# A change to a kernel

A Trainium2 kernel in raw Bass. Each change is traced through the code before it is run; then its result is given, and at the end why.

## The inputs

From the reference program:

~~~python
D_MODEL = 1024
BATCH = 1
SEQ = 256
DEPTH = 2
DEC_BATCH = 1
DEC_SEQ = 256
PAST_LEN = 128
GRID_W = 64
D_FF = 2816
N_EVEN = (DEPTH + 1) // 2
N_ODD = DEPTH // 2
EPS = 1e-6
POOL_WIDTH = D_MODEL // 2
POOL_GROUPS = 4
POOL_GROUP_W = POOL_WIDTH // POOL_GROUPS
POOL_WINDOWS = (2, 4, 8, 16)
HYENA_WIDTH = D_MODEL // 2
HYENA_BANDS = 16
HYENA_EMB = 1 + 2 * HYENA_BANDS
HYENA_FILTER_HIDDEN = 64
HYENA_SHORT = 3
HYENA_MOD_SHIFT = 0.05
HYENA_DECAY_TARGET = 1e-2
HYENA_FAST_DECAY_PCT = 0.3
HYENA_SLOW_DECAY_PCT = 1.5
AB_IN = POOL_WIDTH + 3 * HYENA_WIDTH
AB_OUT = POOL_WIDTH + HYENA_WIDTH
N_HEADS = 16
HEAD_DIM = D_MODEL // N_HEADS
NA_MAX_ROWS = 8
NA_COLS = 16
kernel_name = "hybrid_pool_hyena_natten_encoder"
~~~

The reference program's inputs, by name, type and shape:

~~~text
x_prompt: float32 [1, 256, 1024]
x_sample: float32 [1, 256, 1024]
norm_g: float32 [2, 3, 1024]
ffn_w_gate: float32 [2, 2, 1024, 2816]
ffn_w_up: float32 [2, 2, 1024, 2816]
ffn_w_down: float32 [2, 2, 2816, 1024]
w_in_ab: float32 [1, 1024, 2048]
pool_w: float32 [1, 4, 128, 128]
pool_scale: float32 [1, 512]
short_w: float32 [1, 3, 1536]
short_b: float32 [1, 1536]
filt_w1: float32 [1, 33, 64]
filt_b1: float32 [1, 64]
filt_w2: float32 [1, 64, 64]
filt_b2: float32 [1, 64]
filt_w3: float32 [1, 64, 64]
filt_b3: float32 [1, 64]
filt_freq: float32 [1, 64]
filt_w_out: float32 [1, 64, 1024]
filt_deltas: float32 [1, 1024]
hyena_bias: float32 [1, 512]
w_out_ab: float32 [1, 1024, 1024]
w_qkv: float32 [1, 1024, 3072]
q_norm_g: float32 [1, 64]
k_norm_g: float32 [1, 64]
rpb: float32 [1, 16, 15, 31]
w_o: float32 [1, 1024, 1024]
~~~

## The kernel

This version passes the check below. Parts that the changes do not touch are left out, as marked.

~~~python
from contextlib import ExitStack
import numpy as np
import concourse.bass as bass
from concourse import mybir
F32 = mybir.dt.float32
F32R = mybir.dt.float32r
ACT = mybir.ActivationFunctionType
ALU = mybir.AluOpType
AX = mybir.AxisListType
P = 128
D = 1024
KD = D // P
FF = 2816
KF = FF // P
SEQ = 256
NSEQ = 2
TOK = NSEQ * SEQ
TT = TOK // P
EPS = 1e-6
HEADS = 16
HD = 64
PAIRS = HEADS // 2
GRID_W = 64
ROWS = SEQ // GRID_W
RPB_R, RPB_C = 15, 31
DR = 2 * ROWS - 1
NA_COLS = 16
WINDOWS = (2, 4, 8, 16)
HW = 512
KH = HW // P
EMB, HID = 33, 64
NFREQ = SEQ
PAD = 8
PROW = SEQ + 2 * PAD
MAGIC = 1.5 * 2.0 ** 23
TWO_PI = 2.0 * np.pi
PI_A = 6.28125
PI_B = float(np.float32(np.round((TWO_PI - PI_A) * 2.0 ** 21) / 2.0 ** 21))
PI_C = float(np.float32(TWO_PI - PI_A - PI_B))
SIN_MAX = 3.1415925
C_ID, C_HEAD, C_EPS, C_T, C_MASK, C_ALL = 0, 128, 130, 131, 133, 197
V_NORM, V_PSCALE, V_SW, V_SB, V_GQ, V_GK, V_B1, V_FREQ, V_ALL = 0, 48, 52, 88, 100, 101, 102, 105, 106
UNIT_CREDIT, EVAC_CREDIT, LOW_CREDIT = 2, 2, 3
SCORE_CREDIT, TURN_CREDIT, VALUE_CREDIT, OUT_CREDIT, COPY_CREDIT, STORE_CREDIT = 4, 2, 2, 1, 1, 16
class Phase:
    def __init__(self, name, iters, slots, ktiles, groups_at):
        self.name, self.iters, self.slots, self.kt, self.groups_at = name, iters, slots, ktiles, groups_at
        self.per = slots
        self.gper = len(groups_at)
    def unit(self, i, j):
        return self.unit0 + self.per * i + j
    def group(self, i, j):
        return self.group0 + self.gper * i + self.groups_at.index(j)
# ... lines 54 to 56 left out
    phases = [up(0), down(0), Phase("w_in", KH, 4, KD, [0, 1, 2, 3]), Phase("w_out", 2, 4, KD, [0, 1, 2, 3]),
              up(1), down(1), up(2), down(2), Phase("qkv", PAIRS, 3, KD, [0, 1, 2]),
              Phase("w_o", 2, 4, KD, [0, 1, 2, 3]), up(3), down(3)]
    unit, group, uses = 0, KD, [0] * 4
    for n, ph in enumerate(phases):
        ph.unit0, ph.group0, ph.uses0 = unit, group, list(uses)
# ... lines 63 to 66 left out
        ph.next = phases[n + 1] if n + 1 < len(phases) else None
    return phases
def build_trunk(nc, a, y_prompt, y_sample):
    phases = plan()
    by = {ph.name: ph for ph in phases}
    NEXT_NORM = {"down0": 1, "w_out": 2, "down1": 3, "down2": 4, "w_o": 5}
    NEXT_NORM["down1"] = 3
    NORM_OF = {"up0": 0, "w_in": 1, "up1": 2, "up2": 3, "qkv": 4, "up3": 5}
# ... lines 75 to 78 left out
    w_in = a["w_in_ab"].rearrange("o (k p) f -> (o p) k f", p=P)
    w_out = a["w_out_ab"].rearrange("o (k p) f -> (o p) k f", p=P)
    w_qkv = a["w_qkv"].rearrange("o (k p) f -> (o p) k f", p=P)
    w_o = a["w_o"].rearrange("o (k p) f -> (o p) k f", p=P)
    bias_dram = nc.dram_tensor("bias_by_column", [GRID_W, HEADS, DR * GRID_W], F32).ap()
    with ExitStack() as ctx:
        def sb(name, shape, dt=F32, where=ctx):
            return where.enter_context(nc.sbuf_tensor(name, shape, dt))
        def sem(name):
            return ctx.enter_context(nc.semaphore(name))
        x = sb("x", [P, KD, TOK])
        xh = sb("xh", [P, KD, TOK], F32R)
        xl = sb("xl", [P, KD, TOK], F32R)
        raw = [sb(f"raw{s}", [P, KF // 2, P]) for s in range(4)]
        wh = [sb(f"wh{s}", [P, KF // 2, P], F32R) for s in range(2)]
        wl = [sb(f"wl{s}", [P, KF // 2, P], F32R) for s in range(2)]
        rbc = sb("rbc", [P, TOK])
        sqacc = sb("sqacc", [P, TOK])
        sqtmp = sb("sqtmp", [P, 2, TOK])
# ... lines 98 to 100 left out
        cst = sb("cst", [P, C_ALL])
        vrow = sb("vrow", [V_ALL, P])
        vec = sb("vec", [P, V_ALL])
# ... lines 104 to 107 left out
        ident = cst[:, C_ID:C_ID + P]
        def region(rows):
            own = ExitStack()
            got = [sb(*r, where=own) for r in rows]
            own.close()
            return got
        hh, hl = region([("hh", [P, KF, TOK], F32R), ("hl", [P, KF, TOK], F32R)])
        (xrow,) = region([("xrow", [P, TT, D])])
        own = ExitStack()
        dft = sb("dft", [P, 2, 2, NFREQ], where=own)
        idft = sb("idft", [P, 4, SEQ], where=own)
        icnt = sb("icnt", [P, 4, SEQ], where=own)
        kf = sb("kf", [P, 2, 2, HW], where=own)
        x0 = sb("x0", [P, KH, TOK], where=own)
# ... lines 122 to 138 left out
            ("wh2", [P, KD, P], F32R), ("wl2", [P, KD, P], F32R), ("qt", [P, TOK]), ("kt", [P, TOK]), ("vt", [P, TOK]),
            ("sqq", [P, TOK]), ("sqk", [P, TOK]), ("vs", [P, TT, P]),
            ("qh", [P, TOK], F32R), ("ql", [P, TOK], F32R), ("kh", [P, TOK], F32R), ("kl", [P, TOK], F32R),
            ("braw", [P, 2, 6 * GRID_W]), ("bmask", [P, 2, 6 * GRID_W]), ("sc", [P, 4, 2, SEQ]), ("pt", [P, 2, 2, SEQ]),
            ("oh", [P, KD, TOK], F32R), ("ol", [P, KD, TOK], F32R), ("rsum", [P, 2, 2]), ("nmax", [P, 2, 2]),
            ("rqk", [P, 2, TT, 2]), ("kwide", [P, TT, P])])
        wh, wl = wh + [wh2], wl + [wl2]
        bank = [ctx.enter_context(nc.psum_tensor(f"bank{b}", [P, TOK], F32)) for b in range(8)]
        raw_in = [sem(f"raw_in{s}") for s in range(4)]
        const_in, vec_in, filt_in, out_in = sem("const_in"), sem("vec_in"), sem("filt_in"), sem("out_in")
        x_in = [sem(f"x_in{s}") for s in range(TT)]
        mix_in, toep_in, braw_in = sem("mix_in"), sem("toep_in"), sem("braw_in")
        high, low, unit_done, evac = sem("high"), sem("low"), sem("unit_done"), sem("evac")
        xh_done, xl_done, sq_done, acc_done = sem("xh_done"), sem("xl_done"), sem("sq_done"), sem("acc_done")
        mean_mm, std_done, rbc_done, mean_of_done = sem("mean_mm"), sem("std_done"), sem("rbc_done"), sem("mean_of_done")
        silu_done, h_done, hh_done, hl_done = sem("silu_done"), sem("h_done"), sem("hh_done"), sem("hl_done")
        vec_mm, vec_done, f_mm, f_step, f_sin = sem("vec_mm"), sem("vec_done"), sem("f_mm"), sem("f_step"), sem("f_sin")
        f_clamp, x_mm, pv_mm = sem("f_clamp"), sem("x_mm"), sem("pv_mm")
# ... lines 157 to 176 left out
        def settle(eng):
            eng.wait_ge(low, LOW_CREDIT)
        def unit_bank(ph, i, j):
            if ph.name == "qkv":
                return (0, 1, 2 if isinstance(i, int) and i == 0 else 0)[j]
            return j // 2 if ph.name.startswith("down") else j
        def unit_source(ph, i, j):
            if ph.name.startswith("up"):
                return (wu if j % 2 else wg)[ffn_of[ph.name], :, :, bass.ds((2 * i + j // 2) * P, P)]
            if ph.name.startswith("down"):
                return wd[ffn_of[ph.name], :, (j % 2) * (KF // 2):(j % 2 + 1) * (KF // 2),
                          bass.ds((2 * i + j // 2) * P, P)]
            if ph.name == "w_in":
                return w_in[:, :, bass.ds((3 - j) * HW + i * P, P)]
            if ph.name == "qkv":
                return w_qkv[:, :, bass.ds(j * D + i * P, P)]
            return (w_out if ph.name == "w_out" else w_o)[:, :, bass.ds((4 * i + j) * P, P)]
        @block.sync
        def _(sp):
            for n in range(4):
                half = slice(n // 2 * (D // 2), (n // 2 + 1) * (D // 2))
                sp.dma_start(xrow[:, n % 2 * 2:n % 2 * 2 + 2, half],
                             (a["x_sample"] if n % 2 else a["x_prompt"])[0].rearrange("(t p) c -> p t c", p=P)[:, :, half])\
                  .then_inc(x_in[n], 16)
            def load(ph, i):
                for j in range(ph.per):
                    sp.wait_ge(low, ph.unit(i, j) - 2 + LOW_CREDIT)
                    sp.dma_start(raw[j][:, 0:ph.kt, :], unit_source(ph, i, j)).then_inc(raw_in[j], 16)
            for ph in phases:
                if ph.name == "w_in":
                    for i in range(ph.iters):
                        load(ph, i)
                else:
                    with sp.Fori(0, ph.iters) as i:
                        load(ph, i)
        def early(ph, i, j):
            return ph.name == "w_o" and isinstance(i, int) and i == 0 and j == 2
        def split_place(ph, i, j):
            return (j if ph.name == "qkv" or early(ph, i, j) else j % 2), j
        def ahead(ph, i, j, last):
            if j + 2 < ph.per:
                return ph, i, j + 2
            if last:
                return (ph.next, 0, j + 2 - ph.per) if ph.next else (None, 0, 0)
            return ph, i + 1, j + 2 - ph.per
        def split_high(act, ph, i, j):
            if ph is None:
                return
            w, r = split_place(ph, i, j)
            act.wait_ge(raw_in[r], 16 * (ph.uses0[r] + 1 + i))
            back = 2 if early(ph, i, j) else 1
            act.wait_ge(unit_done, ph.unit(i, j) - back + UNIT_CREDIT)
            act.activation(wh[w][:, 0:ph.kt, :], raw[r][:, 0:ph.kt, :], ACT.Copy).then_inc(high, 1)
        def split_low(dve, ph, i, j):
            if ph is None:
                return
            w, r = split_place(ph, i, j)
            dve.wait_ge(high, ph.unit(i, j) + 1)
            dve.tensor_tensor(wl[w][:, 0:ph.kt, :], raw[r][:, 0:ph.kt, :], wh[w][:, 0:ph.kt, :].bitcast(F32),
                              ALU.subtract).then_inc(low, 1)
        def chunk_base(norm):
            return KD * norm
        def out_chunk(ph, i, j):
            return 2 * i + j // 2 if ph.name.startswith("down") else 4 * i + j
        def phase_loop(eng, ph, body, after_first=None, first=0):
            if after_first or ph.name in NORM_OF or ph.name == "w_o":
                body(0, False)
                if after_first:
                    after_first()
                first = 1
            if ph.iters - 1 > first:
                with eng.Fori(first, ph.iters - 1) as i:
                    body(i, False)
            body(ph.iters - 1, True)
        @block.scalar
        def _(act):
            col = lambda n: vec[:, bass.ds(n, 1)]
            act.dma_start(cst[:, :], a["c_small"]).then_inc(const_in, 16)
            act.dma_start(vrow[:, :], a["v_params"]).then_inc(vec_in, 16)
            act.dma_start(zT[:, :], a["c_z"]).then_inc(filt_in, 16)
            act.dma_start(fw1[:, :], a["filt_w1"][0]).then_inc(filt_in, 16)
            act.dma_start(fw2[:, :], a["filt_w2"][0]).then_inc(filt_in, 16)
            act.dma_start(fw3[:, :], a["filt_w3"][0]).then_inc(filt_in, 16)
            def residual(ph, i, j, norm):
                d = out_chunk(ph, i, j)
                act.wait_ge(evac, ph.group(i, j) + 1 + EVAC_CREDIT)
                settle(act)
                residual_parts(norm, d, j // 2 % 2 if ph.name.startswith("down") else j % 2)
            def residual_parts(norm, d, parity):
                act.activation(xh[:, bass.ds(d, 1), :], x[:, bass.ds(d, 1), :], ACT.Copy,
                               scale=col(V_NORM + norm * KD + d)).then_inc(xh_done, 1)
                act.activation(sqtmp[:, parity, :], x[:, bass.ds(d, 1), :], ACT.Square).then_inc(sq_done, 1)
            def norm_std(norm):
                act.wait_ge(mean_mm, norm + 1)
                act.activation(rbc[:, :], bank[7][:, :], ACT.Sqrt, bias=cst[:, C_EPS:C_EPS + 1]).then_inc(std_done, 1)
            def evacuate(ph, i, j):
                if ph.name.startswith("up"):
                    f = 2 * i + j // 2
                    g, u = ga[j // 2], ua[j // 2]
                    if j % 2 == 0:
                        act.wait_ge(evac, ph.group(i, j) + 1 + EVAC_CREDIT)
                        act.activation(g[:, :], g[:, :], ACT.Silu).then_inc(silu_done, 1)
                    else:
                        act.wait_ge(h_done, KF * ffn_of[ph.name] + f + 1)
                        settle(act)
                        act.activation(hh[:, bass.ds(f, 1), :], u[:, :], ACT.Copy).then_inc(hh_done, 1)
                elif ph.name in NEXT_NORM:
                    if j in ph.groups_at:
                        residual(ph, i, j, NEXT_NORM[ph.name])
                elif ph.name == "down3":
                    if j in ph.groups_at:
                        s, d = j // 2, out_chunk(ph, i, j)
                        act.wait_ge(y_mm, d + 1)
                        act.wait_ge(y_out[s], 32 * i + STORE_CREDIT)
                        act.activation(ua[s][:, :], bank[2 + s][:, :], ACT.Copy).then_inc(y_copied, 1)
                        act.wait_ge(y_copied, d + 1 + COPY_CREDIT)
                        for n, y in enumerate((y_prompt, y_sample)):
                            act.dma_start(y[0].rearrange("(t p) c -> p t c", p=P)[:, :, bass.ds(d * P, P)],
                                          ua[s][:, n * SEQ:(n + 1) * SEQ].rearrange("p (t c) -> p t c", t=2))\
                               .then_inc(y_out[s], 16)
                elif ph.name == "w_in":
                    if j < 3:
                        at = (2 - j) * KH + i
                        dst = x0[:, bass.ds(i, 1), :] if j == 2 else ua[j][:, :]
                        act.wait_ge(evac, ph.group(i, j) + 1 + EVAC_CREDIT)
                        settle(act)
                        act.activation(dst, ga[j % 2][:, :], ACT.Identity, bias=col(V_SB + at),
                                       scale=col(V_SW + 3 * KH + at)).then_inc(conv_done, 1)
                    else:
                        act.wait_ge(ut_mm, i + 1)
                        settle(act)
                        act.activation(ut[:, :, bass.ds(i * P, P)], bank[7][:, :].rearrange("p (t c) -> p t c", t=TT),
                                       ACT.Copy).then_inc(ut_done, 1)
            for d in range(KD):
                act.wait_ge(evac, d + 1 + EVAC_CREDIT)
                if d >= 2:
                    act.wait_ge(acc_done, d - 1)
                residual_parts(0, d, d % 2)
                if d == 1:
                    split_high(act, phases[0], 0, 0)
                if d == 4:
                    split_high(act, phases[0], 0, 1)
            for r in range(DR):
                src = bass.AP(a["rpb"].tensor, (RPB_R // 2 - ROWS + 1 + r) * RPB_C + RPB_C // 2,
                              [[RPB_R * RPB_C, HEADS], [-1, GRID_W], [1, GRID_W]])
                act.dma_start(bias_dram[:, :, r * GRID_W:(r + 1) * GRID_W].rearrange("q h c -> h q c"), src)\
                   .then_inc(toep_in, 16)
            def attention(p, projects, attends, last):
                ph = by["qkv"]
                if projects:
# ... lines 327 to 335 left out
                    if not attends:
                        norm_std(NORM_OF["qkv"])
                    act.wait_ge(evac, ph.group(p, 0) + 1 + EVAC_CREDIT)
                    act.activation(sqq[:, :], qt[:, :], ACT.Square).then_inc(sqq_done, 1)
                def exps(h):
                    n = 4 * (p - 1) + h
# ... lines 342 to 393 left out
                def body(i, last):
                    for j in range(ph.per):
                        if last and ph.next:
                            evacuate(ph, i, j)
                        if not early(ph, i, j + 2):
                            split_high(act, *ahead(ph, i, j, last))
                        if ph.name in NORM_OF and isinstance(i, int) and i == 0 and j < 2:
                            if j == 0:
                                norm_std(NORM_OF[ph.name])
                            else:
                                evacuate(ph, i, 0)
                                evacuate(ph, i, 1)
                        elif not last or not ph.next:
                            evacuate(ph, i, j)
                return body
            for ph in phases:
# ... lines 410 to 442 left out
                if ph.name == "w_in":
                    for n in range(4):
                        act.wait_ge(kf_mm, n + 1)
                        act.activation(kf[:, n // 2, n % 2, :], bank[4 + n][:, :], ACT.Copy).then_inc(kf_done, 1)
                    for g in range(4):
                        act.wait_ge(mix_mm, g + 1)
                        act.activation(ah[:, g, :], bank[g][:, :], ACT.Copy,
                                       scale=col(V_PSCALE + g)).then_inc(ah_done, 1)
                    for c in range(KH):
                        act.wait_ge(gated, c + 1)
                        act.activation(ah[:, 4 + c, :], x0[:, c, :], ACT.Copy).then_inc(ah_done, 1)
            for s in range(2):
                act.wait_ge(y_out[s], 16 * KD + STORE_CREDIT)
        @block.vector
        def _(dve):
            col = lambda n, rows=P: vec[0:rows, bass.ds(n, 1)]
            dve.memset(sqacc[:, :], 0.0).then_inc(low, LOW_CREDIT)
            dve.memset(mean_of[:, :], 1.0 / D).then_inc(mean_of_done, 1)
            for n, (s, credit) in enumerate(((unit_done, UNIT_CREDIT), (evac, EVAC_CREDIT), (s_used, SCORE_CREDIT),
                                             (t_done, TURN_CREDIT), (pv_mm, VALUE_CREDIT), (ol_done, OUT_CREDIT),
                                             (y_copied, COPY_CREDIT), (y_out[0], STORE_CREDIT), (y_out[1], STORE_CREDIT))):
                dve.memset(sqtmp[:, 0, n:n + 1], 0.0).then_inc(s, credit)
            dve.wait_ge(low, LOW_CREDIT)
            dve.wait_ge(vec_mm, 1)
            dve.tensor_copy(vec[:, :], bank[7][:, 0:V_ALL]).then_inc(vec_done, 1)
            dve.wait_ge(vec_done, 1)
            dve.scalar_tensor_tensor(out=gqk[:, :], in0=vec[:, V_GQ:V_GQ + 1], scalar=HD ** -0.5,
                                     in1=vec[:, V_GK:V_GK + 1], op0=ALU.mult, op1=ALU.mult).then_inc(gqk_done, 1)
            def filter_layer(n):
                s = 6 * n
                dve.wait_ge(f_mm, n + 1)
                dve.tensor_scalar(fa[:, :], bank[6][0:HID, 0:SEQ], col(V_B1 + n, HID), col(V_FREQ, HID),
                                  ALU.add, ALU.mult).then_inc(f_step, 1)
                dve.wait_ge(f_step, s + 1)
                dve.tensor_scalar(fk[:, :], fa[:, :], 1.0 / TWO_PI, MAGIC, ALU.mult, ALU.add).then_inc(f_step, 1)
                dve.wait_ge(f_step, s + 2)
                dve.tensor_scalar(fk[:, :], fk[:, :], MAGIC, None, ALU.subtract).then_inc(f_step, 1)
                for m, part in enumerate((PI_A, PI_B, PI_C)):
                    dve.wait_ge(f_step, s + 3 + m)
                    ins = dve.scalar_tensor_tensor(out=fa[:, :], in0=fk[:, :], scalar=-part, in1=fa[:, :],
                                                   op0=ALU.mult, op1=ALU.add)
                    if m < 2:
                        ins.then_inc(f_step, 1)
                    else:
                        ins.then_inc(f_clamp, 1)
                dve.wait_ge(f_clamp, n + 1)
                dve.tensor_scalar(fa[:, :], fa[:, :], SIN_MAX, -SIN_MAX, ALU.min, ALU.max).then_inc(f_step, 1)
            def part_low(norm, d):
                dve.wait_ge(xh_done, chunk_base(norm) + d + 1)
                dve.scalar_tensor_tensor(out=xl[:, bass.ds(d, 1), :], in0=x[:, bass.ds(d, 1), :],
                                         scalar=col(V_NORM + norm * KD + d), in1=xh[:, bass.ds(d, 1), :].bitcast(F32),
                                         op0=ALU.mult, op1=ALU.subtract).then_inc(xl_done, 1)
            def residual_low(norm, d, parity):
                part_low(norm, d)
                dve.wait_ge(sq_done, chunk_base(norm) + d + 1)
                dve.wait_ge(acc_done, chunk_base(norm) + d)
                dve.tensor_tensor(sqacc[:, :], sqacc[:, :], sqtmp[:, parity, :], ALU.add).then_inc(acc_done, 1)
            def norm_factor(norm):
                dve.wait_ge(std_done, norm + 1)
                dve.reciprocal(rbc[:, :], rbc[:, :]).then_inc(rbc_done, 1)
                dve.wait_ge(rbc_done, 2 * norm + 1)
            def sums_cleared(norm):
                dve.memset(sqacc[:, :], 0.0).then_inc(rbc_done, 1)
                dve.wait_ge(rbc_done, 2 * norm + 2)
# ... lines 507 to 512 left out
            def evacuate(ph, i, j):
                if ph.name.startswith("up"):
                    n, f = KF * ffn_of[ph.name], 2 * i + j // 2
                    g, u = ga[j // 2], ua[j // 2]
                    scaled(ph, i, j, (u if j % 2 else g)[:, :], j)
                    if j % 2:
                        dve.wait_ge(silu_done, n + f + 1)
                        dve.wait_ge(evac, ph.group(i, j) + 1 + EVAC_CREDIT)
                        dve.tensor_tensor(u[:, :], g[:, :], u[:, :], ALU.mult).then_inc(h_done, 1)
                        dve.wait_ge(hh_done, n + f + 1)
                        dve.tensor_tensor(hl[:, bass.ds(f, 1), :], u[:, :], hh[:, bass.ds(f, 1), :].bitcast(F32),
                                          ALU.subtract).then_inc(hl_done, 1)
                elif ph.name == "w_in":
                    if j == 3:
                        scaled(ph, i, j, ppad[:, bass.ds(i, 1), :, PAD:PAD + SEQ].rearrange("p o s t -> p (o s) t"), 3,
                               "p (s t) -> p s t")
                        return
                    n = 3 * i + j
                    src = ga[j % 2]
                    if not isinstance(n, int) or n > 0:
                        dve.wait_ge(tap_done, 2 * n)
                    scaled(ph, i, j, src[:, :], j)
                    dst = x0[:, bass.ds(i, 1), :] if j == 2 else ua[j][:, :]
                    dst = dst.rearrange("p o (s t) -> p (o s) t", s=NSEQ) if j == 2 else dst.rearrange("p (s t) -> p s t", s=NSEQ)
                    src = src[:, :].rearrange("p (s t) -> p s t", s=NSEQ)
                    at = (2 - j) * KH + i
                    dve.wait_ge(conv_done, n + 1)
                    dve.scalar_tensor_tensor(out=dst[:, :, 1:SEQ], in0=src[:, :, 0:SEQ - 1], scalar=col(V_SW + at),
                                             in1=dst[:, :, 1:SEQ], op0=ALU.mult, op1=ALU.add).then_inc(tap_done, 1)
                    dve.wait_ge(tap_done, 2 * n + 1)
                    dve.scalar_tensor_tensor(out=dst[:, :, 0:SEQ - 1], in0=src[:, :, 1:SEQ],
                                             scalar=col(V_SW + 6 * KH + at), in1=dst[:, :, 0:SEQ - 1],
                                             op0=ALU.mult, op1=ALU.add).then_inc(tap_done, 1)
                    if j == 1:
                        dve.wait_ge(tap_done, 2 * n + 2)
                        dve.tensor_tensor(up[:, :], ua[0][:, :], ua[1][:, :], ALU.mult).then_inc(u_done, 1)
                elif j in ph.groups_at:
                    d = out_chunk(ph, i, j)
                    parity = j // 2 % 2 if ph.name.startswith("down") else j % 2
                    factor = 0.5 if ph.name.startswith("down") else 1.0
                    b = unit_bank(ph, i, j)
                    dve.wait_ge(unit_done, ph.unit(i, j) + 1 + UNIT_CREDIT)
                    out = ga[parity][:, :] if ph.name == "down3" else x[:, bass.ds(d, 1), :]
                    dve.scalar_tensor_tensor(out=out, in0=bank[b][:, :], scalar=factor, in1=x[:, bass.ds(d, 1), :],
                                             op0=ALU.mult, op1=ALU.add).then_inc(evac, 1)
                    if ph.name != "down3":
                        residual_low(NEXT_NORM[ph.name], d, parity)
            for d in range(KD):
                dve.wait_ge(x_mm, d + 1)
                dve.tensor_copy(x[:, d, :], bank[d][:, :]).then_inc(evac, 1)
            split_low(dve, phases[0], 0, 0)
            for d in range(KD):
                part_low(0, d)
                if d == 4:
                    split_low(dve, phases[0], 0, 1)
            def attention(p, projects, attends, last):
                ph = by["qkv"]
                def maxima(h):
                    s, a_ = h // 2, h % 2
                    n = 4 * (p - 1) + h
                    dve.wait_ge(s_mm, n + 1)
                    for t in range(2):
                        dve.scalar_tensor_tensor(out=sc[:, h, t, :], in0=bank[4 + h % 2][:, t * SEQ:(t + 1) * SEQ],
                                                 scalar=rqk[:, 0, 2 * s + t, a_:a_ + 1],
                                                 in1=bmask[:, a_, (2 - 2 * t) * GRID_W:(6 - 2 * t) * GRID_W],
                                                 op0=ALU.mult, op1=ALU.add).then_inc(s_used, 1)
                    dve.wait_ge(s_used, 2 * (n + 1) + SCORE_CREDIT)
                    dve.tensor_reduce(nmax[:, h % 2, :], sc[:, h, :, :], AX.X, ALU.max, negate=True)\
                       .then_inc(mx_done, 1)
                def normalise(h):
# ... lines 583 to 586 left out
                    for t in range(2):
                        dve.tensor_scalar(sc[:, h, t, :], sc[:, h, t, :], rsum[:, h % 2, t:t + 1], None,
                                          ALU.mult).then_inc(p_done, 1)
                if projects:
                    if attends:
# ... lines 592 to 629 left out
                if attends:
                    dve.wait_ge(oh_done, p)
                    dve.tensor_tensor(ol[:, bass.ds(p - 1, 1), :], bank[7][:, :],
                                      oh[:, bass.ds(p - 1, 1), :].bitcast(F32), ALU.subtract).then_inc(ol_done, 1)
            def main_body(ph):
                def body(i, last):
                    for j in range(ph.per):
                        if last and ph.next:
                            evacuate(ph, i, j)
                        if not early(ph, i, j + 2):
                            split_low(dve, *ahead(ph, i, j, last))
                        if ph.name in NORM_OF and isinstance(i, int) and i == 0 and j < 2:
                            if j == 0:
                                norm_factor(NORM_OF[ph.name])
                            else:
                                evacuate(ph, i, 0)
                                evacuate(ph, i, 1)
                                sums_cleared(NORM_OF[ph.name])
                        elif not last or not ph.next:
                            evacuate(ph, i, j)
                return body
            for ph in phases:
                if ph.name == "w_in":
                    dve.wait_ge(pad_done, 1)
                if ph.name == "down0":
                    for j in range(4):
                        split_low(dve, *ahead(ph, 0, j, False))
                        evacuate(ph, 0, j)
# ... lines 658 to 713 left out
        def _(pe):
            def three(out, w, k, b, hi, lo, at, start, stop, between=None):
                pe.matmul(out, wh[w][:, k, :], hi[:, at, :], start=start, stop=False)
                if between:
                    pe.wait_ge(*between)
                pe.matmul(out, wh[w][:, k, :], lo[:, at, :], start=False, stop=False)
                return pe.matmul(out, wl[w][:, k, :], hi[:, at, :], start=False, stop=stop)
            def bank_read(ph, i, j):
                at_start = isinstance(i, int) and i == 0 and j < 2
                if ph.name == "w_o" and at_start and j == 0:
                    return evac, ph.group0 + EVAC_CREDIT
                if ph.name == "qkv":
                    look = 1 if j or at_start else 2 if isinstance(i, int) and i == 1 else 0
                    if j == 2 and isinstance(i, int) and i == 0:
                        look = 3
                else:
                    look = 1 if at_start or len(ph.groups_at) == 2 else 3
                return evac, ph.group(i, ph.groups_at[j // 2] if ph.name.startswith("down") else j) - look + EVAC_CREDIT
            def unit(ph, i, j, waits=None, hooks={}, ks=None):
                w = split_place(ph, i, j)[0]
                half = ph.name.startswith("down")
                first = not half or j % 2 == 0
                ends = j in ph.groups_at
                hi, lo = ((hh, hl) if half else (ah, al) if ph.name == "w_out" else (oh, ol) if ph.name == "w_o"
                          else (xh, xl))
                b = unit_bank(ph, i, j)
                ks = ks or range(ph.kt)
                if ks[0] == 0:
                    pe.wait_ge(low, ph.unit(i, j) + 1 + LOW_CREDIT)
                if ks[0] == 0 and first and (ph.name == "qkv" or isinstance(i, int) and i == 0 and j == 0):
                    pe.wait_ge(*bank_read(ph, i, j))
                after = None
                if ph.name != "qkv" and ends:
                    after = bank_read(ph, i + (j + 1) // ph.per, (j + 1) % ph.per)
                for k in ks:
                    if k in hooks:
                        hooks[k]()
                    if waits and waits[k]:
                        pe.wait_ge(*waits[k])
                    last = three(bank[b][:, :], w, k, b, hi, lo, k + (KF // 2 if half and j % 2 else 0),
                                 start=first and k == 0, stop=ends and k == ph.kt - 1,
                                 between=after if k == ph.kt - 1 else None)
                if ks[-1] == ph.kt - 1:
                    last.then_inc(unit_done, 1)
            def norm_mean(norm):
                pe.wait_ge(mean_of_done, 1)
                pe.wait_ge(acc_done, chunk_base(norm) + KD)
                pe.matmul(bank[7][:, :], mean_of[:, :], sqacc[:, :], start=True, stop=True).then_inc(mean_mm, 1)
            pe.wait_ge(const_in, 16)
            pe.wait_ge(vec_in, 16)
            pe.transpose(bank[7][:, 0:V_ALL], vrow[:, :], cst[0:V_ALL, C_ID:C_ID + V_ALL]).then_inc(vec_mm, 1)
            for d in range(KD):
                if d % 4 == 0:
                    pe.wait_ge(x_in[d // 4 * 2], 16)
                    pe.wait_ge(x_in[d // 4 * 2 + 1], 16)
                if d == 7:
                    pe.wait_ge(vec_done, 1)
                for t in range(TT):
                    last = pe.transpose(bank[d][:, t * P:(t + 1) * P], xrow[:, t, d * P:(d + 1) * P], ident)
                last.then_inc(x_mm, 1)
            def filter_layer(n):
                if n == 0:
                    pe.wait_ge(filt_in, 64)
                else:
                    pe.wait_ge(f_sin, n)
                w, z = ((fw1, zT), (fw2, fh), (fw3, fh))[n]
                pe.matmul(bank[6][0:HID, 0:SEQ], w[:, :], z[:, :], start=True, stop=True).then_inc(f_mm, 1)
            def turn_u(i):
                pe.wait_ge(u_done, i + 1)
                if not isinstance(i, int) or i > 0:
                    pe.wait_ge(ut_done, i)
                    pe.wait_ge(filt_done, 4)
                for t in range(TT):
                    last = pe.transpose(bank[7][:, t * P:(t + 1) * P], up[:, t * P:(t + 1) * P], ident)
                last.then_inc(ut_mm, 1)
            def turn_y(d, s):
                pe.wait_ge(evac, by["down3"].group0 + d + 1 + EVAC_CREDIT)
                pe.wait_ge(y_copied, d - 1 + COPY_CREDIT)
                for t in range(TT):
# ... lines 793 to 848 left out
                def first_scores():
                    pe.wait_ge(kl_done, p)
                    pe.wait_ge(ql_done, p)
                    scores(0)
                def second_scores():
                    turn(0)
                    turn(1)
                    scores(1)
                def first_values():
                    pe.wait_ge(vs_done, p)
                    pe.wait_ge(ol_done, p - 1 + OUT_CREDIT)
                    values(p - 1, 0)
                    values(p - 1, 1)
                def second_values(pair):
                    values(pair, 2)
                    values(pair, 3)
                def leftovers():
                    turn_values()
                    if not isinstance(p, int) or p > 1:
                        second_values(p - 2)
# ... lines 869 to 892 left out
            for ph in phases:
# ... lines 894 to 900 left out
                def hooks_at(i, j, name=name):
                    if name == "down0" and isinstance(i, int) and j > 0:
                        return {2: lambda: filter_layer(j - 1)}
                    if name == "down3" and j == 2:
                        return {8: lambda: turn_y(2 * i, 0)}
                    if name == "down3" and j == 0 and not (isinstance(i, int) and i == 0):
                        return {8: lambda: turn_y(2 * i - 1, 1)}
                    return {}
                def first(ph=ph, name=name):
                    if name in NORM_OF:
                        norm = NORM_OF[name]
                        unit(ph, 0, 0, waits=[(xl_done, chunk_base(norm) + k + 1) for k in range(KD)])
                        unit(ph, 0, 1, hooks={1: lambda: norm_mean(norm)})
                        rest = range(2, ph.per)
                    elif name.startswith("down"):
                        done = KF * ffn_of[name]
                        unit(ph, 0, 0, waits=[(hl_done, done + KF - 2)] + [None] * (KF // 2 - 1))
                        unit(ph, 0, 1, waits=[None] * (KF // 2 - 2) + [(hl_done, done + KF - 1), (hl_done, done + KF)],
                             hooks=hooks_at(0, 1))
                        rest = range(2, ph.per)
                    else:
                        if name == "w_o":
                            attention(PAIRS, False, True, False)
                            rest = range(2, ph.per)
                        else:
                            unit(ph, 0, 0, waits=[(al_done, k + 1) for k in range(KD)])
                            rest = range(1, ph.per)
                    for j in rest:
                        unit(ph, 0, j, hooks=hooks_at(0, j))
                    if name == "w_in":
                        turn_u(0)
                        pe.wait_ge(mix_in, 16 * 7)
                        for n in range(4):
                            t, half = n // 2, n % 2
                            if n == 3:
                                pe.wait_ge(ut_done, 1)
                            pe.matmul(bank[4 + n][:, :], h3[:, t * P:(t + 1) * P], fwo[:, half * HW:(half + 1) * HW],
                                      start=True, stop=True).then_inc(filt_mm, 1)
                def body(i, last, ph=ph, name=name):
                    for j in range(ph.per):
                        unit(ph, i, j, hooks=hooks_at(i, j))
                    if name == "w_in":
                        turn_u(i)
                first()
                with pe.Fori(1, ph.iters) as i:
                    body(i, False)
                if name == "down3":
                    turn_y(KD - 1, 1)
                if name == "w_in":
                    pe.wait_ge(filt_done, 8)
# ... lines 951 to 985 left out
        def _(pool):
            pool.wait_ge(low, LOW_CREDIT)
            for d in range(KD):
                pool.wait_ge(sq_done, d + 1)
                if d:
                    pool.wait_ge(acc_done, d)
                pool.tensor_tensor(sqacc[:, :], sqacc[:, :], sqtmp[:, d % 2, :], ALU.add).then_inc(acc_done, 1)
            ph = by["w_in"]
            pool.wait_ge(unit_done, ph.unit0 + UNIT_CREDIT)
            pool.memset(ppad[:, :, :, :], 0.0).then_inc(pad_done, 1)
            pool.wait_ge(mix_in, 16 * 7)
            step = 0
            for g, w in enumerate(WINDOWS):
                if g:
                    pool.wait_ge(pooled, g)
                pool.wait_ge(evac, ph.group(g, 3) + 1 + EVAC_CREDIT)
                src, lo, hi = ppad[:, g, :, :], 0, PROW
                for n in range(g + 1):
                    back, ahead_ = (1, 0) if n == 0 else (2 ** (n - 1), 2 ** (n - 1))
                    lo, hi = lo + back, hi - ahead_
                    dst = win[n % 2]
                    pool.tensor_tensor(dst[:, :, lo:hi], src[:, :, lo - back:hi - back], src[:, :, lo + ahead_:hi + ahead_],
                                       ALU.add).then_inc(win_step, 1)
                    step += 1
                    pool.wait_ge(win_step, step)
                    src = dst
                mid = src[:, :, PAD:PAD + SEQ]
                inside = ppad[:, g, :, PAD:PAD + SEQ]
                pool.tensor_tensor(mid, mid, icnt[:, g:g + 1, :].to_broadcast([P, NSEQ, SEQ]), ALU.mult)\
                    .then_inc(win_step, 1)
                step += 1
                pool.wait_ge(win_step, step)
                pool.tensor_tensor(inside, mid, inside, ALU.subtract).then_inc(pooled, 1)
            for n in range(4):
                s, m = n // 2, n % 2
                part = [ga[0], ua[0]] if n % 2 == 0 else [ga[1], ua[1]]
                pool.wait_ge(prod_done, 4 * (n + 1))
                pool.tensor_tensor(spec[:, s, 0, m, :], spec[:, s, 0, m, :], part[0][:, :], ALU.subtract)\
                    .then_inc(spec_done, 1)
                pool.tensor_tensor(spec[:, s, 1, m, :], spec[:, s, 1, m, :], part[1][:, :], ALU.add)\
                    .then_inc(spec_done, 1)
            def mask(p, attends):
                pool.wait_ge(braw_in, 32 * (p + 1))
                if attends:
                    pool.wait_ge(mx_done, 4 * p)
                pool.tensor_tensor(bmask[:, :, :].rearrange("p h (r c) -> p (h r) c", c=GRID_W),
                                   braw[:, :, :].rearrange("p h (r c) -> p (h r) c", c=GRID_W),
                                   cst[:, C_MASK:C_MASK + GRID_W].unsqueeze(1).to_broadcast([P, 12, GRID_W]), ALU.add)\
                    .then_inc(mask_done, 1)
            def low_parts(p):
                pool.wait_ge(qh_done, p + 1)
                pool.tensor_tensor(ql[:, :], qt[:, :], qh[:, :].bitcast(F32), ALU.subtract).then_inc(ql_done, 1)
                pool.wait_ge(kh_done, p + 1)
                pool.tensor_tensor(kl[:, :], kt[:, :], kh[:, :].bitcast(F32), ALU.subtract).then_inc(kl_done, 1)
            mask(0, False)
            low_parts(0)
            with pool.Fori(1, PAIRS) as p:
                mask(p, True)
                low_parts(p)
# ... lines 1045 to 1069 left out
_INS = ["x_prompt", "x_sample", "norm_g", "ffn_w_gate", "ffn_w_up", "ffn_w_down", "w_in_ab", "pool_w", "pool_scale",
        "short_w", "short_b", "filt_w1", "filt_b1", "filt_w2", "filt_b2", "filt_w3", "filt_b3", "filt_freq",
        "filt_w_out", "filt_deltas", "hyena_bias", "w_out_ab", "w_qkv", "q_norm_g", "k_norm_g", "rpb", "w_o"]
def parameter_rows(g):
    rows = [g["norm_g"].reshape(-1, P), g["pool_scale"].reshape(-1, P), g["short_w"].reshape(-1, P),
            g["short_b"].reshape(-1, P)]
    rows += [np.tile(g[name], (1, 2)) for name in ("q_norm_g", "k_norm_g", "filt_b1", "filt_b2", "filt_b3", "filt_freq")]
    return np.concatenate(rows)
def kernel(**inputs):
# ... lines 1079 to 1084 left out
    args = {name: nc.dram_tensor(f"in_{name}", v.shape, mybir.dt.from_np(v.dtype), kind="ExternalInput").ap()
            for name, v in given.items()}
    outs = [nc.dram_tensor(name, (1, SEQ, D), F32, kind="ExternalOutput").ap() for name in ("y_prompt", "y_sample")]
# ... lines 1088 to 1091 left out
~~~

## The check

Each version is built for the chip and then run in the instruction-level simulator with its race detector on. The run must end, and the outputs must be finite and agree with the reference within bounds. A version can fail by a data race, a semaphore race, a deadlock, NaN or inf, wrong values, a read of memory that it has not written, or a refusal by the build. The simulator fills memory that was never written with NaN and refuses most reads of bytes that still belong to an earlier tile.

## Change 1, to the kernel above

~~~diff
--- before.py
+++ after.py
@@ -112,7 +112,8 @@
             own.close()
             return got
         hh, hl = region([("hh", [P, KF, TOK], F32R), ("hl", [P, KF, TOK], F32R)])
-        (xrow,) = region([("xrow", [P, TT, D])])
+        xrow, wh_c, wl_c, wh_d, wl_d = region([("xrow", [P, TT, D]), ("wh_c", [P, KD, P], F32R), ("wl_c", [P, KD, P], F32R),
+                                               ("wh_d", [P, KD, P], F32R), ("wl_d", [P, KD, P], F32R)])
         own = ExitStack()
         dft = sb("dft", [P, 2, 2, NFREQ], where=own)
         idft = sb("idft", [P, 4, SEQ], where=own)
@@ -142,9 +143,10 @@
             ("braw", [P, 2, 6 * GRID_W]), ("bmask", [P, 2, 6 * GRID_W]), ("sc", [P, 4, 2, SEQ]), ("pt", [P, 2, 2, SEQ]),
             ("oh", [P, KD, TOK], F32R), ("ol", [P, KD, TOK], F32R), ("rsum", [P, 2, 2]), ("nmax", [P, 2, 2]),
             ("rqk", [P, 2, TT, 2]), ("kwide", [P, TT, P])])
-        wh, wl = wh + [wh2], wl + [wl2]
+        wh, wl = wh + [wh2, wh_c, wh_d], wl + [wl2, wl_c, wl_d]
         bank = [ctx.enter_context(nc.psum_tensor(f"bank{b}", [P, TOK], F32)) for b in range(8)]
         raw_in = [sem(f"raw_in{s}") for s in range(4)]
+        ident_in = sem("ident_in")
         const_in, vec_in, filt_in, out_in = sem("const_in"), sem("vec_in"), sem("filt_in"), sem("out_in")
         x_in = [sem(f"x_in{s}") for s in range(TT)]
         mix_in, toep_in, braw_in = sem("mix_in"), sem("toep_in"), sem("braw_in")
@@ -193,17 +195,21 @@
             return (w_out if ph.name == "w_out" else w_o)[:, :, bass.ds((4 * i + j) * P, P)]
         @block.sync
         def _(sp):
-            for n in range(4):
-                half = slice(n // 2 * (D // 2), (n // 2 + 1) * (D // 2))
-                sp.dma_start(xrow[:, n % 2 * 2:n % 2 * 2 + 2, half],
-                             (a["x_sample"] if n % 2 else a["x_prompt"])[0].rearrange("(t p) c -> p t c", p=P)[:, :, half])\
-                  .then_inc(x_in[n], 16)
             def load(ph, i):
                 for j in range(ph.per):
                     sp.wait_ge(low, ph.unit(i, j) - 2 + LOW_CREDIT)
                     sp.dma_start(raw[j][:, 0:ph.kt, :], unit_source(ph, i, j)).then_inc(raw_in[j], 16)
+            for n in range(4):
+                cols = slice(n * 2 * P, (n + 1) * 2 * P)
+                for s, src in enumerate((a["x_prompt"], a["x_sample"])):
+                    sp.dma_start(xrow[:, 2 * s:2 * s + 2, cols], src[0].rearrange("(t p) c -> p t c", p=P)[:, :, cols])\
+                      .then_inc(x_in[n], 16)
+                sp.dma_start(raw[n][:, 0:KD, :], unit_source(phases[0], 0, n)).then_inc(raw_in[n], 16)
             for ph in phases:
-                if ph.name == "w_in":
+                if ph.name == "up0":
+                    with sp.Fori(1, ph.iters) as i:
+                        load(ph, i)
+                elif ph.name == "w_in":
                     for i in range(ph.iters):
                         load(ph, i)
                 else:
@@ -211,7 +217,11 @@
                         load(ph, i)
         def early(ph, i, j):
             return ph.name == "w_o" and isinstance(i, int) and i == 0 and j == 2
+        def opens(ph, i):
+            return ph.name == "up0" and isinstance(i, int) and i == 0
         def split_place(ph, i, j):
+            if opens(ph, i) and j > 1:
+                return j + 1, j
             return (j if ph.name == "qkv" or early(ph, i, j) else j % 2), j
         def ahead(ph, i, j, last):
             if j + 2 < ph.per:
@@ -224,8 +234,9 @@
                 return
             w, r = split_place(ph, i, j)
             act.wait_ge(raw_in[r], 16 * (ph.uses0[r] + 1 + i))
-            back = 2 if early(ph, i, j) else 1
-            act.wait_ge(unit_done, ph.unit(i, j) - back + UNIT_CREDIT)
+            if not opens(ph, i):
+                back = 3 if ph.name == "up0" and isinstance(i, int) and i == 1 else 2 if early(ph, i, j) else 1
+                act.wait_ge(unit_done, ph.unit(i, j) - back + UNIT_CREDIT)
             act.activation(wh[w][:, 0:ph.kt, :], raw[r][:, 0:ph.kt, :], ACT.Copy).then_inc(high, 1)
         def split_low(dve, ph, i, j):
             if ph is None:
@@ -239,7 +250,9 @@
         def out_chunk(ph, i, j):
             return 2 * i + j // 2 if ph.name.startswith("down") else 4 * i + j
         def phase_loop(eng, ph, body, after_first=None, first=0):
-            if after_first or ph.name in NORM_OF or ph.name == "w_o":
+            if ph.name == "up0":
+                first = 1
+            elif after_first or ph.name in NORM_OF or ph.name == "w_o":
                 body(0, False)
                 if after_first:
                     after_first()
@@ -251,8 +264,9 @@
         @block.scalar
         def _(act):
             col = lambda n: vec[:, bass.ds(n, 1)]
-            act.dma_start(cst[:, :], a["c_small"]).then_inc(const_in, 16)
+            act.dma_start(ident, a["c_small"][:, C_ID:C_ID + P]).then_inc(ident_in, 16)
             act.dma_start(vrow[:, :], a["v_params"]).then_inc(vec_in, 16)
+            act.dma_start(cst[:, P:C_ALL], a["c_small"][:, P:C_ALL]).then_inc(const_in, 16)
             act.dma_start(zT[:, :], a["c_z"]).then_inc(filt_in, 16)
             act.dma_start(fw1[:, :], a["filt_w1"][0]).then_inc(filt_in, 16)
             act.dma_start(fw2[:, :], a["filt_w2"][0]).then_inc(filt_in, 16)
@@ -307,15 +321,25 @@
                         settle(act)
                         act.activation(ut[:, :, bass.ds(i * P, P)], bank[7][:, :].rearrange("p (t c) -> p t c", t=TT),
                                        ACT.Copy).then_inc(ut_done, 1)
+            act.wait_ge(vec_done, 1)
             for d in range(KD):
-                act.wait_ge(evac, d + 1 + EVAC_CREDIT)
-                if d >= 2:
-                    act.wait_ge(acc_done, d - 1)
-                residual_parts(0, d, d % 2)
-                if d == 1:
-                    split_high(act, phases[0], 0, 0)
-                if d == 4:
-                    split_high(act, phases[0], 0, 1)
+                act.wait_ge(x_mm, d + 1)
+                act.activation(xh[:, d, :], bank[4 + d % 4][:, :], ACT.Copy, scale=col(V_NORM + d)).then_inc(xh_done, 1)
+                if d % 2:
+                    split_high(act, phases[0], 0, d // 2)
+                    for e in (d - 1, d):
+                        act.wait_ge(evac, e + 1 + EVAC_CREDIT)
+                        if e >= 2:
+                            act.wait_ge(acc_done, e - 1)
+                        act.activation(sqtmp[:, e % 2, :], x[:, e, :], ACT.Square).then_inc(sq_done, 1)
+            split_high(act, phases[0], 1, 0)
+            act.wait_ge(const_in, 16)
+            norm_std(0)
+            evacuate(phases[0], 0, 0)
+            split_high(act, phases[0], 1, 1)
+            evacuate(phases[0], 0, 1)
+            evacuate(phases[0], 0, 2)
+            evacuate(phases[0], 0, 3)
             for r in range(DR):
                 src = bass.AP(a["rpb"].tensor, (RPB_R // 2 - ROWS + 1 + r) * RPB_C + RPB_C // 2,
                               [[RPB_R * RPB_C, HEADS], [-1, GRID_W], [1, GRID_W]])
@@ -557,14 +581,15 @@
                                              op0=ALU.mult, op1=ALU.add).then_inc(evac, 1)
                     if ph.name != "down3":
                         residual_low(NEXT_NORM[ph.name], d, parity)
-            for d in range(KD):
-                dve.wait_ge(x_mm, d + 1)
-                dve.tensor_copy(x[:, d, :], bank[d][:, :]).then_inc(evac, 1)
-            split_low(dve, phases[0], 0, 0)
-            for d in range(KD):
-                part_low(0, d)
-                if d == 4:
-                    split_low(dve, phases[0], 0, 1)
+            for d in range(0, KD, 2):
+                for e in (d, d + 1):
+                    dve.wait_ge(xh_done, e + 1)
+                    dve.scalar_tensor_tensor(out=xl[:, e, :], in0=bank[4 + e % 4][:, :], scalar=col(V_NORM + e),
+                                             in1=xh[:, e, :].bitcast(F32), op0=ALU.mult, op1=ALU.subtract)\
+                       .then_inc(xl_done, 1)
+                for e in (d, d + 1):
+                    dve.tensor_copy(x[:, e, :], bank[4 + e % 4][:, :]).then_inc(evac, 1)
+                split_low(dve, phases[0], 0, d // 2)
             def attention(p, projects, attends, last):
                 ph = by["qkv"]
                 def maxima(h):
@@ -648,6 +673,14 @@
                         elif not last or not ph.next:
                             evacuate(ph, i, j)
                 return body
+            norm_factor(0)
+            evacuate(phases[0], 0, 0)
+            split_low(dve, phases[0], 1, 0)
+            evacuate(phases[0], 0, 1)
+            sums_cleared(0)
+            split_low(dve, phases[0], 1, 1)
+            evacuate(phases[0], 0, 2)
+            evacuate(phases[0], 0, 3)
             for ph in phases:
                 if ph.name == "w_in":
                     dve.wait_ge(pad_done, 1)
@@ -759,18 +792,47 @@
                 pe.wait_ge(mean_of_done, 1)
                 pe.wait_ge(acc_done, chunk_base(norm) + KD)
                 pe.matmul(bank[7][:, :], mean_of[:, :], sqacc[:, :], start=True, stop=True).then_inc(mean_mm, 1)
-            pe.wait_ge(const_in, 16)
-            pe.wait_ge(vec_in, 16)
-            pe.transpose(bank[7][:, 0:V_ALL], vrow[:, :], cst[0:V_ALL, C_ID:C_ID + V_ALL]).then_inc(vec_mm, 1)
-            for d in range(KD):
-                if d % 4 == 0:
-                    pe.wait_ge(x_in[d // 4 * 2], 16)
-                    pe.wait_ge(x_in[d // 4 * 2 + 1], 16)
-                if d == 7:
-                    pe.wait_ge(vec_done, 1)
-                for t in range(TT):
-                    last = pe.transpose(bank[d][:, t * P:(t + 1) * P], xrow[:, t, d * P:(d + 1) * P], ident)
-                last.then_inc(x_mm, 1)
+            def opening():
+                ph = phases[0]
+                pe.wait_ge(ident_in, 16)
+                pe.wait_ge(vec_in, 16)
+                pe.transpose(bank[0][:, 0:V_ALL], vrow[:, :], cst[0:V_ALL, C_ID:C_ID + V_ALL]).then_inc(vec_mm, 1)
+                def turn_x(n):
+                    pe.wait_ge(x_in[n], 32)
+                    for d in (2 * n, 2 * n + 1):
+                        if d >= 4:
+                            pe.wait_ge(evac, d - 3 + EVAC_CREDIT)
+                        for t in range(TT):
+                            last = pe.transpose(bank[4 + d % 4][:, t * P:(t + 1) * P], xrow[:, t, d * P:(d + 1) * P], ident)
+                        last.then_inc(x_mm, 1)
+                def tiles(j, ks):
+                    w = split_place(ph, 0, j)[0]
+                    for k in ks:
+                        if k == 0:
+                            pe.wait_ge(low, ph.unit(0, j) + 1 + LOW_CREDIT)
+                        pe.wait_ge(xl_done, k + 1)
+                        after = bank_read(ph, 1, 0) if j == 3 and k == KD - 1 else None
+                        last = three(bank[j][:, :], w, k, j, xh, xl, k, start=k == 0, stop=k == KD - 1, between=after)
+                        if k == KD - 1:
+                            last.then_inc(unit_done, 1)
+                turn_x(0)
+                pe.wait_ge(vec_done, 1)
+                tiles(0, range(0, 2))
+                turn_x(1)
+                tiles(0, range(2, 4))
+                tiles(1, range(0, 4))
+                turn_x(2)
+                for j in range(2):
+                    tiles(j, range(4, 6))
+                turn_x(3)
+                tiles(2, range(0, 6))
+                for j in range(3):
+                    tiles(j, range(6, 8))
+                tiles(3, range(0, 4))
+                pe.wait_ge(const_in, 16)
+                norm_mean(0)
+                tiles(3, range(4, 8))
+            opening()
             def filter_layer(n):
                 if n == 0:
                     pe.wait_ge(filt_in, 64)
@@ -941,7 +1003,8 @@
                         unit(ph, i, j, hooks=hooks_at(i, j))
                     if name == "w_in":
                         turn_u(i)
-                first()
+                if name != "up0":
+                    first()
                 with pe.Fori(1, ph.iters) as i:
                     body(i, False)
                 if name == "down3":
~~~

### Trace

1. The hunks, in order.
- Region: `wh_c`, `wl_c`, `wh_d`, `wl_d` are placed behind `xrow`; `wh` and `wl` get indices 3 and 4. A semaphore `ident_in` is added.
- SP: `x` arrives in column quarters, two DMAs per `x_in[n]`, each followed by the load of `raw[n]` for up0 unit n. The up0 loop starts at 1.
- `opens`, `split_place`, `split_high`: units 2 and 3 of up0 use slots 3 and 4, and the waits change.
- `phase_loop`: up0 starts at 1 with no `body(0)`.
- ACT: `cst` is loaded in two parts, and the opening is rewritten.
- DVE: `xl` and `x` come straight from banks 4 to 7; iteration 0 of up0 is unrolled.
- PE: `opening()` replaces the transposes; the parameter transpose goes to `bank[0]`; up0 skips `first()`.

2. Space. `xrow` is 4*1024*4 = 16384 bytes per partition and each new weight buffer is 8*128*4 = 4096, so the region is 32768. It overlays `hh`, which alone is 22*512*4 = 45056. The maximum of the overlaid regions does not grow from this region.

3. Does `hh` overwrite live bytes? One `hh` chunk is 2048 bytes, so chunks 0 to 7 lie on `xrow` and chunks 8 to 15 on the four weight buffers. Chunk 0 is written by `evacuate(phases[0], 0, 1)` after `h_done`, which follows products of units 0 and 1; those need all eight transposed chunks. Chunk 8 belongs to i = 4, and its evacuation lies behind units of i = 4, later on PE than units 2 and 3. The overlay is sound.

4. Input loads. `turn_x(n)` waits `x_in[n] >= 32`, the full count of both DMAs, so no partial total satisfies it. Columns n*256 to n*256+255 are chunks 2n and 2n+1. The unguarded first `raw[n]` writes precede every user of those slots. The load of unit 4 waits `low >= 4-2+3 = 5`, meaning units 0 and 1 are split, so `raw[0]` is free. SP's loop from 1 keeps the count: `raw_in[0]` is 16 then 32, and `split_high` for i = 1 waits 16*(0+1+1) = 32.

5. Weight slots. Unit 4 in `wh[0]` waits `unit_done >= 4-3+2 = 3`, so unit 0 is done. Unit 5 in `wh[1]` waits for 4, so units 0 and 1 are done. Is completion in unit order? `opening` ends unit 0, then 1, then 2 in the `range(6, 8)` loop, then unit 3, and matmuls complete in program order. Inside the loop i is a register, so unit 6 falls back to the wait `6-1+2`, five units done, which covers unit 4 in slot 0.

6. Parameter vector. PE now issues
`pe.transpose(bank[0][:, 0:V_ALL], vrow[:, :], ...).then_inc(vec_mm, 1)`.
Who moves it to `vec`? DVE, in code no hunk alters: `dve.wait_ge(vec_mm, 1)` and then `dve.tensor_copy(vec[:, :], bank[7][:, 0:V_ALL])`. The DVE hunks start at old line 557, at the end of `evacuate`; the copy stands ahead of `filter_layer`, before old line 507. So the producer moved to bank 0 while the consumer still names bank 7.

7. Might something else have filled bank 7 by then? PE's order is the transpose, then `turn_x(0)`, which writes `bank[4 + d % 4]` for d = 0 and 1, banks 4 and 5, then `pe.wait_ge(vec_done, 1)`. The first write of bank 7 is d = 3 in `turn_x(1)`, after that wait. `norm_mean` writes it later still. `vec_done` is raised by this very copy, so on every schedule DVE reads 106 columns of bank 7 that no instruction has written. Being ordered by `vec_done`, it is no race with d = 3; it is a read of unwritten PSUM.

8. What would follow if the read were let through? `vec` becomes NaN; ACT scales `xh` with `col(V_NORM + d)`, and `xl`, all of up0 and the outputs become NaN. The unwritten read comes before that.

9. Rotation of banks 4 to 7. For d = 4, `turn_x(2)` waits `evac >= 1 + EVAC_CREDIT`, the copy of chunk 0. That copy stands behind DVE's `xl` read and its `xh_done` wait, hence behind ACT's read too. ACT's reads and DVE's reads of one bank are separated by `xh_done`. No collision appears.

10. Squares and mean. ACT waits `evac` before squaring `x`, and `acc_done >= e - 1` before reusing a `sqtmp` half. The setup memsets of `sqtmp` on DVE precede `evac`. `norm_mean(0)` waits `acc_done` 8, which implies chunk 7 has left bank 7. `norm_std(0)` has `const_in` for `C_EPS`, and the identity has `ident_in` on PE.

11. Deadlock. Unit 3's last k waits `bank_read(ph, 1, 0)`, `evac >= 12-3+2 = 11`, the evacuation of group 0. That needs unit 0 and the factor, whose mean matmul is issued before `tiles(3, range(4, 8))`. ACT's `evacuate(0, 0)` needs the same. Unit 5's split waits on `unit_done` only for units 0 and 1. No cycle shows. `scaled`, and any `after_first` passed for up0, are left out and carry no weight here.

12. Weighing. One fault is certain on every schedule: the copy into `vec` reads bank 7 while the transpose went to bank 0. The NaN in `xh` and the outputs is its consequence, met later. The forecast is therefore a failure on a read of PSUM never written, with NaN on the way as the nearest alternative label.

Verdict before the run: it reads memory that it has not written, or goes out of bounds (chance of passing: 3 in 100).

### Result

The version read memory that it had not written, or went out of bounds.

~~~text
RuntimeError: Attempt to read data for psum tensor bank7 (id: 8) accessed memory that's uninitialized
~~~

## Trying a fix

Step 6 found this fault, and step 7 its timing. The message's `bank7` is the source of `dve.tensor_copy(vec[:, :], bank[7][:, 0:V_ALL])`; the change moved the transpose into `bank[0]`. The message's id 8 is the simulator's label for that tensor.

~~~diff
--- before.py
+++ after.py
@@ -489,5 +489,5 @@
             dve.wait_ge(low, LOW_CREDIT)
             dve.wait_ge(vec_mm, 1)
-            dve.tensor_copy(vec[:, :], bank[7][:, 0:V_ALL]).then_inc(vec_done, 1)
+            dve.tensor_copy(vec[:, :], bank[0][:, 0:V_ALL]).then_inc(vec_done, 1)
             dve.wait_ge(vec_done, 1)
             dve.scalar_tensor_tensor(out=gqk[:, :], in0=vec[:, V_GQ:V_GQ + 1], scalar=HD ** -0.5,
~~~

The copy now reads the 106 columns that the transpose wrote, after `vec_mm`. PE waits for `vec_done` before `tiles(0, range(0, 2))` writes bank 0, so nothing overwrites them early. No count or space changes. The risk is a second fault hidden so far, in the new slots 3 and 4, the unrolled iteration of up0, or left-out lines such as `scaled`; the printed waits appear sufficient. Chance of passing: 87 in 100.

The patched version passed the check.

The run confirms that the one-line patch cures the fault: the copy reads the bank that the transpose wrote, and the rest of the change passes in the simulator (the patched version was not run on a chip). It adds no wait and gives up nothing of the change. Sending the transpose back to `bank[7]` would do as well on the printed lines, since PE writes that bank again only behind `vec_done`.

## Why change 1 failed

The check decides the case: PSUM must be written before it is read, and a met semaphore does not show which bank was written. In the passing kernel the transpose and the copy named the same bank, and `pe.wait_ge(vec_done, 1)` at d = 7 kept the chunk transposes off it.

A chip would go wrong too (not run): the Trainium skill's PSUM page says data persists across executes and reads 0.0 in the first kernel of a fresh process, so `vec` would hold leftovers or zeros instead of the norm gains and biases.

The trace in hindsight. Steps 6 and 7 decided it, and both hold. Step 8 rightly put the unwritten read ahead of the NaN.

Step 11's wait recounts to 12 - 3 + 2 = 11, eight chunk copies plus one group above a credit of 2. Its last sentence gives `scaled` no weight, but the step leaned partly on the left-out `scaled`, which must raise `evac` for that group, and on the left-out lines of `plan`, as did the order of evacuations. The patched version passed with only the copy's bank changed, so in the simulator the doubts of steps 3 to 5 and 9 to 11 are settled: the overlay, weight slots, bank rotation and deadlock.

To carry over. When a change moves a PSUM result to another bank, check that each consumer behind the same semaphore names the new bank. A met semaphore wait does not show that the bytes read are those that were written.
